# A change to a kernel

A Trainium2 kernel in raw Bass. Each change is traced through the code before it is run; then its result is given, and at the end why.

## The inputs

From the reference program:

~~~python
D_MODEL = 1024
BATCH = 1
SEQ = 256
DEPTH = 2
MIX_WIDTH = D_MODEL
SSD_HEADS = 8
SSD_HEAD_DIM = 64
SSD_INNER = SSD_HEADS * SSD_HEAD_DIM
SSD_GROUPS = 2
SSD_STATE = 128
SSD_CONV = 4
SSD_CHUNK = 256
SSD_XBC = SSD_INNER + 2 * SSD_GROUPS * SSD_STATE
SC_HEADS = 4
SC_HEAD_DIM = 64
SC_WIDTH = SC_HEADS * SC_HEAD_DIM
SC_CONV = 3
NSA_HEADS = 4
NSA_HEAD_DIM = 64
NSA_WIDTH = NSA_HEADS * NSA_HEAD_DIM
NSA_KV = NSA_HEAD_DIM
CMP_BLOCK = 32
CMP_STRIDE = 16
CMP_HIDDEN = 128
SEL_BLOCK = 64
SEL_TOPK = 16
SEL_LOCAL = 2
WINDOW = 512
Q_BLOCK = 128
ROPE_THETA = 10000.0
D_FF = 2752
FFN_CONV = 3
EPS = 1e-6
NEG = -1e30
FORCE = 1e9
IN_SIZES = (SSD_INNER, SSD_XBC, SSD_HEADS, SC_WIDTH, SC_WIDTH, SC_WIDTH, NSA_WIDTH,
            NSA_KV, NSA_KV, NSA_KV, NSA_KV, NSA_KV, NSA_KV, 3 * NSA_HEADS)
N_IN = sum(IN_SIZES)
GRID_W = 64
CTX_LEN = 256
N_MIXERS = 4
N_MOD = 9
D_FF_2 = 2816
ROPE_BASE = 10000.0
ROPE_DIM = 64
NEG_INF = -1e30
MLA_HEADS = 8
MLA_Q_RANK = 512
MLA_NOPE = 128
def setup_inputs(seed=0):
    out = dict(first_inputs(seed))
    for name, value in second_inputs(seed + 1).items():
        if name != "x":
            out[name + "_2"] = value
    return out
def setup_inputs(seed=0):
    import zlib
    import numpy as np
    out = dict(_drawn_inputs(seed))
    spreads = {}
    factors = {'ssd_d': 5.875,
     'ssd_norm_w': 3.509,
     'cmp_k_pos': 8.0,
     'cmp_v_pos': 8.0,
     'ffn_norm_w': 3.17,
     'ffn_conv_b': 3.16,
     'final_norm_w': 2.776,
     'mod_b_2': 2.872,
     'norm_g_2': 8.0,
     'final_norm_g_2': 2.802,
     'mla_q_norm_2': 8.0,
     'mla_kv_norm_2': 8.0,
     'swa_sink_2': 8.0}
    for name, (base, spread) in spreads.items():
        noise = np.random.default_rng([zlib.crc32(name.encode()), seed]).standard_normal(out[name].shape)
        drawn = base * np.exp(spread * noise) if base else spread * noise
        out[name] = jnp.asarray(drawn.astype(out[name].dtype))
    for name, factor in factors.items():
        out[name] = (out[name] * factor).astype(out[name].dtype)
    return out
~~~

## The kernel

This version passes the check below. Parts that the changes do not touch are left out, as marked.

~~~python
from contextlib import ExitStack
import concourse.bass as bass
import numpy as np
from concourse import mybir
F32 = mybir.dt.float32
F32R = mybir.dt.float32r
ALU = mybir.AluOpType
ACT = mybir.ActivationFunctionType
AXX = mybir.AxisListType.X
P = 128
DM = 1024
KD = DM // P
T = 256
# ... lines 14 to 22 left out
CMP_BLOCK, CMP_STRIDE, N_CMP = 32, 16, 15
# ... lines 24 to 29 left out
MLA_HEADS, SWA_HEADS, SWA_KV = 8, 16, 4
# ... lines 31 to 49 left out
WIDTH = {name: width for name, _, width in STAGES}
# ... lines 51 to 66 left out
for _name, _count, _ in STAGES:
# ... lines 68 to 107 left out
for _k, (_name, _n, _) in enumerate(ORDER):
# ... lines 109 to 127 left out
CONSTS, CONST_W = table([("ident", P), ("tri", 2 * T), ("rot", P), ("cos1", T), ("sin1", T), ("cos2", T), ("sin2", T),
# ... lines 129 to 137 left out
class Chain:
    def __init__(self, eng, sem):
        self.eng, self.sem, self.n = eng, sem, 0
    def __call__(self, ins):
        self.n += 1
        ins.then_inc(self.sem, 1)
        self.eng.wait_ge(self.sem, self.n)
# ... lines 145 to 173 left out
def two_blocks(nc, xT, ctxT, params_d, consts_d, weights, out_d):
    ctx = ExitStack()
    with ctx:
# ... lines 177 to 185 left out
        def S(name):
            if name not in sems:
                sems[name] = ctx.enter_context(nc.semaphore(name))
            return sems[name]
# ... lines 190 to 227 left out
        A = bytes_at[0]
# ... lines 229 to 248 left out
        swr = sb("swr", [P, 2, 2 * T], at=A)
# ... lines 250 to 260 left out
        bank = [ctx.enter_context(nc.psum_tensor(f"bank{b}", [P, 512], F32)) for b in range(8)]
# ... lines 262 to 264 left out
        def con(name, a=0, b=None):
            at, w = CONSTS[name]
            return consts[:, at + a:at + (w if b is None else b)]
# ... lines 268 to 271 left out
        ident = con("ident")
# ... lines 273 to 282 left out
        lat_lo = [sb(f"lat_lo{i}", [P, 3, 512], F32R, at=H + 16384 * i + 10240) for i in range(2)]
        key_rope, at = region(6 * 512, 512)
        pairs = []
        for _ in range(2):
            qn, at = region(at, 2, 512)
            qr, at = region(at, 512)
            qrot, at = region(at, T)
            kn, at = region(at, 2, 512)
            vv, at = region(at, 4, T)
            pairs.append((qn, qr, qrot, kn, vv))
        lat, _ = region(7 * 512 + 3840, 6, 512)
        swP = sb("swP", [P, 2, 2, 512], at=M)
        swPT = sb("swPT", [P, 2, 2, 512], at=M + 8192)
        sq_q, at = region(KD * 2 * T, 8, T)
        sq_qrot, at = region(at, 8, T)
        sq_k, at = region(at, SWA_KV, 512)
        sq_v, at = region(at, 4, T)
        def latent_low(k):
# ... lines 301 to 308 stand in the diff
        def h_of(N):
            return h_wide if N > T else h_thin
        def raw_of(k, shifted=False):
            if k == KD - 1:
                return raw_end if shifted else raw_last
            return [x[:, k, :] for x in raw_in]
        def hidden(half, N):
            return half[:, :].rearrange("p (n t) -> p n t", t=N)
        def mod(l, c, k, s):
            q = (l * N_MOD + c) * KD + k
            return modT[:, q, s:s + 1]
        def ctx_scaled(k):
            return sil[:, k % 2, k // 2 % 2 * T:k // 2 % 2 * T + T]
        def part_bank(m, s):
            return bank[6] if (m, s) == (KD - 2, 1) else bank[4] if s else bank[4 + m % 2]
        mla_out_bank = bank[2][:, :]
        swa_out_bank = bank[0][:, 0:T]
        def out_bank(m):
            return bank[(0, 2, 3, 4, 5, 6, 0, 2)[m]]
        def token_sum(b):
            return bank[7][:, 4 * b:4 * b + 4]
        rstd_spread = bank[7][:, T:2 * T]
        def head_sum(b):
            return bank[1][:, 4 * b:4 * b + 4]
        head_rstd = bank[1][:, T:2 * T]
        def in_bank(j):
            return bank[(j + 1) % 2 if j < 9 else 0]
        halves = (slice(0, 64), slice(64, P))
        def compressed(u):
            return bank[1][:, 0:2 * N_CMP] if u else bank[2][:, T:T + 2 * N_CMP]
        def nsa_unit(u):
            i, b = u // 2, u % 2
# ... lines 341 to 346 stand in the diff
        @block.sync
        def _(sp):
            for q in (0, 2, 3):
                sp.dma_start(res[:, 2 * q:2 * q + 2, 0:T], xT[:, 2 * q:2 * q + 2, :]).then_inc(S(f"x_in{q}"), 16)
            sp.sem_inc(S("raw_free"), RAW)
            for k, (name, n, width) in enumerate(ORDER):
                if (name, n) == ("l0_in", IN_ORDER[3]):
                    sp.dma_start(params[:, KD:PARAM_W], params_d[:, KD:PARAM_W]).then_inc(S("params_in"), 16)
                if (name, n) == ("l0_in", IN_ORDER[4]):
                    sp.dma_start(consts[:, P:CONST_W], consts_d[:, P:CONST_W]).then_inc(S("consts_in"), 16)
                if (name, n) == ("l0_out", 0):
                    sp.dma_start(res[:, :, T:2 * T], ctxT).then_inc(S("ctx_in"), 16)
                sp.wait_ge(S("raw_free"), k + 1)
                slot = raw_slot(name, n)
                src = weights[name][n]
                if name == "mod":
                    src = weights[name][n * P:(n + 1) * P].rearrange("q p k -> q (p k)")
# ... lines 364 to 372 left out
        def _(pool):
# ... lines 374 to 402 left out
        def _(pe):
            tally = Tally()
            take = tally.take
            def mm(out, lhsT, rhs, start, stop):
                return nc.tensor.matmul(out, lhsT, rhs, start=start, stop=stop, skip_group_check=True)
# ... lines 408 to 435 left out
            def cols(w, a, n=P):
                return both(w, slice(None), slice(a, a + n))
# ... lines 438 to 450 left out
            def keep_clock(n):
                for _ in range(n):
# ... lines 453 to 488 left out
            def norm_by_stream():
# ... lines 490 to 492 left out
                def one(s):
                    at = slice(s * T, (s + 1) * T)
# ... lines 495 to 501 left out
            def first_norm():
# ... lines 503 to 505 left out
                def one(_):
# ... lines 507 to 523 left out
            def first_panels(name, order, ready, sums, sums_at=4):
                ws = {}
                for s in order:
                    at = slice(s * T, (s + 1) * T)
                    for n in range(2):
                        for k in range(KD):
# ... lines 530 to 533 left out
                            for half in range(2):
                                last = mm3(bank[2 * n + half][:, at], cols(ws[n], (half * KD + k) * P),
                                           both(h_wide, slice(None), k, at), k == 0, k == KD - 1)
# ... lines 537 to 540 left out
            def project_by_stream(name, ready):
# ... lines 542 to 544 left out
                for n in range(KD // 2):
                    w = panel(name, n)
                    for s, at in ((0, slice(0, T)), (1, slice(T, 2 * T))) if n == KD // 2 - 1 else ((0, slice(0, 2 * T)),):
                        for t in range(2):
# ... lines 549 to 554 left out
                            for k in range(0 if m else MLA_OUT_BEGUN, KD):
                                if m == 0:
                                    ready(k)
                                last = mm3(o[:, at], cols(w, (t * KD + k) * P), both(h, slice(None), k, at),
# ... lines 559 to 566 left out
            def down_by_stream(name, mid_base):
# ... lines 568 to 570 left out
                def tile(m, w, k, at, s=0):
                    return mm3(part_bank(m, s)[:, at], cols(w, k * P), both(f, slice(None), k, at), k == 0, k == HALF_FF - 1)
                ws = []
                for m in range(KD):
# ... lines 575 to 577 left out
                    for k in range(HALF_FF):
                        if m == 0 and k in (0, HALF_FF - 1):
                            pe.wait_ge(S("ff_mid"), mid_base + HALF_FF - (0 if k else 1))
                        last = tile(m, ws[m], k, slice(0, 2 * T if m < KD - 2 else T))
                    last.then_inc(S("panels_used" if m < KD - 2 else "part_done"), 1)
                for m in (KD - 2, KD - 1):
                    if m == KD - 1:
                        pe.wait_ge(S("res_done"), b + KD - 1)
                    for k in range(HALF_FF):
                        last = tile(m, ws[m], k, slice(T, 2 * T), 1)
# ... lines 588 to 591 left out
            def project(name, N, ready):
                b = take("res_done", KD)
                h = h_of(N)
                for n in range(KD // 2):
                    w = panel(name, n)
                    for t in range(2):
# ... lines 598 to 600 left out
                        for k in range(0 if m else SWA_OUT_BEGUN, KD):
                            if m == 0:
                                ready(k)
                            last = mm3(bank[4 + t][:, 0:N] if m else swa_out_bank, cols(w, (t * KD + k) * P),
                                       both(h, slice(None), k), k == 0, k == KD - 1)
                        last.then_inc(S("panels_used" if t else "half_panel"), 1)
            def down(name, N, mid_base):
# ... lines 608 to 611 left out
                for n in [panel_at(name, step) for step in range(KD * per)]:
# ... lines 613 to 616 left out
                    for k in range(HALF_FF):
# ... lines 618 to 622 left out
                        else:
                            last = mm3(bank[4 + m % 2][:, 0:N], cols(w, k * P), both(f, slice(None), at), *edges)
                    last.then_inc(S("panels_used"), 1)
            def up(name, count, N, sem, ready=None, first=0):
                b = take(sem, count)
                h = h_of(N)
                for n in range(first, count):
                    w = panel(name, n)
                    if n >= 2:
                        pe.wait_ge(S(sem), b + n - 1)
                    for half in range(2):
                        o = bank[2 * (n % 2) + half][:, 0:N]
                        for k in range(KD):
                            if ready and n == half == 0:
                                ready(k)
                            last = mm3(o, cols(w, (half * KD + k) * P), both(h, slice(None), k), k == 0, k == KD - 1)
# ... lines 639 to 694 left out
            def mixers(l):
# ... lines 696 to 703 left out
                for k in range(KD):
# ... lines 705 to 709 left out
                    for tb in range(2):
                        o, x = bank[2 + tb][:, 0:T], both(h, slice(None), k, slice(tb * P, (tb + 1) * P))
# ... lines 712 to 754 left out
                def in_steps(a, b):
                    for i in range(a, b):
# ... lines 757 to 761 left out
                        last = mm3(in_bank(j)[:, t * T:(t + 1) * T], cols(held[0], (t * KD + k) * P),
                                   both(h, slice(None), k), k == 0, k == KD - 1)
# ... lines 764 to 776 left out
                for i, t in enumerate((U_KCVC, U_KS, U_Q, U_Q + 1)):
                    last = mm(bank[2 + i // 2][:, (i % 2) * T:(i % 2 + 1) * T], con("rot"), U[:, t, PAD:UW], True, True)
# ... lines 779 to 785 left out
                tri = con("tri").rearrange("p (b t) -> p b t", b=2)
# ... lines 787 to 801 left out
                for i in range(CMP_BLOCK // 2):
                    for c in range(2):
                        rows, at = 64 * c + 32 * (i % 2), (16 * c + i) * N_CMP
                        last = mm(bank[6][rows:rows + 32, 0:P], tpos[:, at:at + 32], ws[c][:, i * P:(i + 1) * P], i < 2, i >= 14)
# ... lines 806 to 808 left out
                def scores(u):
                    i, _, qs, W = nsa_unit(u)
# ... lines 811 to 816 left out
                    for r in range(2):
                        for h2, rows in enumerate(halves):
                            mm(bank[2 + h2][:, r * W:(r + 1) * W], krq[rows, 2 + i, qs], krq[rows, r ^ h2, 0:W], True, True)
# ... lines 820 to 856 left out
                def head_pair(t):
# ... lines 858 to 861 left out
                    for kb, to, at in ((0, slice(0, T), slice(0, T)), (1, slice(P, T), slice(T, 384))):
                        for h2, rows in enumerate(halves):
                            hh = 2 * t + h2
                            last = mm(o[rows, to], xdt[:, kb, hh * 64:(hh + 1) * 64], p[:, h2, at], kb == 0, kb == 1)
                    last.then_inc(S("ssd_y"), 1)
                def flips(u):
                    _, b, _, _ = nsa_unit(u)
# ... lines 869 to 883 left out
                def product(u):
                    _, b, _, _ = nsa_unit(u)
                    pe.wait_ge(S("nsa_turned"), n0 + u + 1)
                    o = bank[6 + u % 2]
                    for h2, rows in enumerate(halves):
                        mm(o[rows, 0:P], vc[:, :], nPCT[0:N_CMP, h2, :], True, False)
                    for c in range(2 * b + 2):
                        branch, kb = divmod(c, b + 1)
                        for h2, rows in enumerate(halves):
                            last = mm(o[rows, 0:P], tm[:, kb, 8 + 64 * branch:72 + 64 * branch],
# ... lines 894 to 898 left out
                def out_part(n, ks):
                    for t in range(2):
                        for k in ks:
# ... lines 902 to 906 left out
                            last = mm3(out_bank(2 * n + t)[:, 0:T], cols(ws[n], (t * KD + k) * P), both(h, slice(None), k),
# ... lines 908 to 978 left out
            for i, n in ((2, 1), (3, 3)):
                w = panel("mla_down", n)
                pe.wait_ge(S("lat_evac"), i - 1)
                for t in range(2 if n < 3 else 1):
                    for k in range(KD):
                        last = mm3(bank[2 * (i % 2) + t][:, :], cols(w, (t * KD + k) * P), both(h, slice(None), k),
                                   k == 0, k == KD - 1)
                last.then_inc(S("panels_used"), 1)
            b, a, c = take("norm_sq", 4), take("sq_added", 2), take("rms_done", 1)
            pe.wait_ge(S("rms_done"), c)
            pe.wait_ge(S("norm_sq"), b + 4)
            pe.wait_ge(S("sq_added"), a + 2)
            for b4 in range(4):
                blk = slice(b4 * P, (b4 + 1) * P)
                mm(bank[7][:, 4 * b4:4 * b4 + 4], sq_sum[:, blk], inv[512][:, 0:4], True, False)
                last = mm(bank[7][:, 4 * b4:4 * b4 + 4], sq[:, 1, blk], inv[512][:, 0:4], False, True)
            last.then_inc(S("norm_sum"), 1)
            pe.wait_ge(S("lat_evac"), 4)
            mm(bank[4][:, 0:T], con("rot"), key_rope[:, 0:T], True, True).then_inc(S("rotated"), 1)
# ... lines 998 to 1005 stand in the diff
                for k in range(K):
                    wh, wl = cols(w, at0 + k * P)
                    mm(o, wh, lat_hi[:, src + k, :], k == 0, False)
                    mm(o, wl, lat_hi[:, src + k, :], False, False)
                for k in range(K):
                    if p == 0 and t in (0, 4):
                        pe.wait_ge(S("q_low" if t else "kv_low"), k + 1)
                    last = mm(o, cols(w, at0 + k * P)[0], latent_low(src + k), False, k == K - 1)
                return last
            def pair_keys(p):
                w = panel(f"mla_pair{p}", 1)
                if p == 0:
# ... lines 1018 to 1025 stand in the diff
                        b4 = 2 * (t - 2) + tb
                        o, blk = pair_bank(p, t)[:, tb * T:(tb + 1) * T], slice(b4 * P, (b4 + 1) * P)
                        for k in range(2):
                            wh, wl = cols(w, 512 + k * T, T)
                            mm(o, lat_hi[:, 4 + k, blk], wh, k == 0, False)
                            mm(o, lat_hi[:, 4 + k, blk], wl, False, False)
                            last = mm(o, latent_low(4 + k)[:, blk], wh, False, k == 1)
                    last.then_inc(S("pair_tile" if t == 2 else "panels_used"), 1)
            def pair_queries(p, scores=None):
                w = panel(f"mla_pair{p}", 0)
                if p == 0:
                    pe.wait_ge(S("q_high"), 4)
                for t in range(4, 7):
# ... lines 1039 to 1048 stand in the diff
                if u:
                    pe.wait_ge(S("lat_max"), u)
                if b == 0:
                    pe.wait_ge(S("pair_rope"), p + 1)
                for h2 in range(2):
                    mm(bank[h2][:, 0:W], qn[:, h2, q], kn[:, h2, 2 * T - W:2 * T], True, False)
                if b < 2:
                    for h2, rows in enumerate(halves):
                        mm(bank[h2][:, 0:T], qrot[rows, q], key_rope[rows, 0:T], False, False)
                for h2, rows in enumerate(halves):
                    last = mm(bank[h2][:, W - T:W], qr[rows, q], key_rope[rows, T:2 * T], False, True)
                last.then_inc(S("lat_scored"), 1)
            def lat_flips(u):
                W = lat_unit(u)[3]
                for h2 in range(2):
                    pe.wait_ge(S("lat_probs"), 2 * u + h2 + 1)
                    if u:
                        pe.wait_ge(S("lat_turned"), 2 * u + h2 - 1)
# ... lines 1067 to 1070 left out
            def lat_products(u):
                p, b, _, W = lat_unit(u)
                vv, nk = pairs[p % 2][4], W // P
# ... lines 1074 to 1080 left out
                last.then_inc(S("lat_prod"), 1)
            def mla_out_ready(k):
                pe.wait_ge(S("lat_low"), 4 * (k // 2) + 4)
            def mla_out_begin(a, b):
                w = panel("mla_o", 0)
                for k in range(a, b):
                    mla_out_ready(k)
                    mm3(mla_out_bank, cols(w, k * P), both(h, slice(None), k), k == 0, False)
            pair_keys(0)
            pair_queries(0)
            pair_keys(1)
            pe.wait_ge(S("key_rope"), 1)
            lat_scores(0)
            pair_queries(1, lambda: lat_scores(1))
            for u in range(16):
                lat_flips(u)
                if u >= 14:
# ... lines 1098 to 1105 stand in the diff
                    pair_queries(u // 4 + 1)
            sums = project_by_stream("mla_o", mla_out_ready)
# ... lines 1108 to 1119 stand in the diff
                if u == 0:
                    pe.wait_ge(S("swa_evac"), 6)
                    pe.wait_ge(S("swa_rope"), 4)
                elif u >= 2:
                    pe.wait_ge(S("swa_max"), u - 1)
                if u == 12:
                    pe.wait_ge(S("swa_rope"), 5)
                for a, x in ((0, sq_qrot), (T, sq_q)):
                    for h2, rows in enumerate(heads):
                        last = mm(bank[2 * (u % 2) + h2][:, a:a + T], x[rows, i, q],
                                  sq_k[rows, i // 4 * 2 + (i // 2 % 2 ^ h2), a:a + T], True, True)
                last.then_inc(S("swa_scored"), 1)
            for n in range(7):
                w = panel_part("swa_qkv", n, 0)
                if 2 <= n <= 4:
                    pe.wait_ge(S("swa_evac"), n - 1)
                if n == 0:
                    for k in range(KD):
# ... lines 1138 to 1140 left out
                        for t in range(2):
                            last = mm3(bank[0][:, t * T:(t + 1) * T], cols(w, (t * KD + k) * P),
                                       both(h, slice(None), k, slice(0, T)), k == t == 0, k == KD - 1)
                        if k == 4:
                            sums(1)
                for t in range(2) if n else ():
                    if n < 4:
                        for k in range(KD):
                            if n == 1 and t == 0 and k == KD // 2:
                                panel("swa_qkv", n)
                            last = mm3(bank[n % 2][:, t * T:(t + 1) * T], cols(w, (t * KD + k) * P),
                                       both(h, slice(None), k, slice(0, T)), k == 0, k == KD - 1)
                    elif n < 6:
                        if t:
                            continue
                        for k in range(KD):
                            if n == 4:
                                ready(1, k)
                            last = mm3(bank[2 * (n % 2)][:, :], cols(w, k * P), both(h, slice(None), k),
                                       k == 0, k == KD - 1)
                    else:
                        for tb in range(2):
                            c = 2 * t + tb
                            if c == 2:
                                swa_scores(0)
                                swa_scores(1)
                            elif c == 3:
                                swa_scores(2)
# ... lines 1169 to 1182 stand in the diff
                        pe.wait_ge(S("swa_turned"), 2 * u + h2 - 1)
                    pe.wait_ge(S("swa_probs"), 2 * u + h2 + 1)
                    for c in range(4):
                        last = nc.tensor.transpose(bank[4 + h2][:, c * P:(c + 1) * P],
                                                   swP[:, u % 2, h2, c * P:(c + 1) * P], ident)
                    last.then_inc(S("swa_flips"), 1)
            def swa_products(u):
                i, _, _, heads = swa_unit(u)
                pe.wait_ge(S("swa_turned"), 2 * u + 2)
                if u == 0:
                    pe.wait_ge(S("swa_evac"), 7)
                elif u >= 2:
                    pe.wait_ge(S("swa_low"), u - 1)
                for c in range(4):
                    for h2, rows in enumerate(heads):
                        last = mm(bank[6 + u % 2][rows, 0:P], sq_v[:, c, i // 2 * 64:(i // 2 + 1) * 64],
                                  swPT[:, u % 2, h2, c * P:(c + 1) * P], c == 0, c == 3)
# ... lines 1200 to 1202 left out
            def swa_out_begin(a, b):
                w = panel("swa_o", 0)
                for k in range(a, b):
                    swa_out_ready(k)
                    mm3(swa_out_bank, cols(w, k * P), both(h_thin, slice(None), k), k == 0, False)
# ... lines 1208 to 1223 left out
        def _(act):
# ... lines 1225 to 1277 left out
            def second_high(i):
                part, half = divmod(i, 2)
                s = half_slot("l1_in", 1)
                if part == 0:
# ... lines 1282 to 1284 left out
                    at = slice(half * KD // 2 * P, (half + 1) * KD // 2 * P)
                    run(w_hi[s][:, at], raw[raw_slot("l1_in", 1)][:, at], ACT.Copy)
                else:
                    if half == 0:
                        act.wait_ge(S(f"landed{raw_slot('l1_in', 2)}"), landed_value("l1_in", 2))
                    ks = slice(half * KD // 2, (half + 1) * KD // 2)
# ... lines 1291 to 1294 left out
            def res_square(N, layers=False):
# ... lines 1296 to 1298 left out
                one, _ = square_apart(KD, lambda k: res[:, k, 0:N], N, 7)
# ... lines 1300 to 1333 left out
            def enter(after, tools, shift, first=True, x_done=None, c_half=None):
                _, part, root = tools
                b = take("norm_scaled", 2 * KD)
                def tile(n):
                    s, k = divmod(n, KD)
                    at = slice(s * T, (s + 1) * T)
# ... lines 1340 to 1374 left out
            def first_input():
                slot, s = raw_slot("l0_in", 0), half_slot("l0_in", 0)
                for i in range(4):
# ... lines 1378 to 1382 left out
                    at = slice(*FRONT[i])
# ... lines 1384 to 1533 left out
            def mixers(l):
# ... lines 1535 to 1578 left out
                def condition(i):
                    if l == 0:
                        rows = cond[:, :, :].rearrange("p s (q k) -> p s q k", k=KD)
                        act.wait_ge(S("cond_spread"), i + 1)
                        for j in range(4):
                            k, s = divmod(4 * i + j, 2)
                            last = run(rows[:, s, :, k], bank[7][:, j * P:(j + 1) * P], ACT.Silu, scale=float(DM))
# ... lines 1586 to 1654 left out
                def copies(u):
                    W = nsa_unit(u)[3]
# ... lines 1657 to 1663 left out
                def out(u):
                    i, _, qs, _ = nsa_unit(u)
                    act.wait_ge(S("nsa_prod"), n0 + u + 1)
                    run(nsa_y[:, i, qs], bank[6 + u % 2][:, 0:P], ACT.Copy).then_inc(S("nsa_out"), 1)
# ... lines 1668 to 1670 left out
                square_y, _ = square_apart(4, lambda k: yss[:, k, :], T, 1)
# ... lines 1672 to 1742 left out
            square_q, _ = square_apart(4, lambda k: bank[2 - k // 2 * 2 + k % 2][:, :], 2 * T, 7)
# ... lines 1744 to 1762 left out
            panel_done("mla_down", 3)
            run(key_rope, bank[2][:, :], ACT.Copy).then_inc(S("lat_evac"), 1)
            high("mla_pair0", 0)
            act.wait_ge(S("norm_sum"), take("norm_sum", 0))
            run(q_scale[:, 0, :], bank[7][:, 0:16].rearrange("p (b c) -> p b c", b=4)[:, :, 0], ACT.Sqrt,
                bias=eps[:, :]).then_inc(S("rms_done"), 1)
            def pair_evac(p, tiles):
                qn, qr, qrot, kn, vv = pairs[p % 2]
                dst = [kn[:, 0, :], kn[:, 1, :], vv[:, 0:2, :], vv[:, 2:4, :], qn[:, 0, :], qn[:, 1, :], qr]
                for t in tiles:
                    if t in (3, 6):
                        panel_done(f"mla_pair{p}", 1 if t == 3 else 0)
                    else:
                        act.wait_ge(S("pair_tile"), 5 * p + t + (1 if t < 3 else 0))
                    src = pair_bank(p, t)[:, :]
                    if t in (2, 3):
                        src = src.rearrange("p (a t) -> p a t", a=2)
# ... lines 1780 to 1785 stand in the diff
                _, b, _, W = lat_unit(u)
                s = stat[:, u % 2, :]
                act.wait_ge(S("lat_max"), u + 1)
                p = latP[:, u % 2, h2, 0:W]
                run(p, p, ACT.Exp, bias=s[:, 2 + h2:3 + h2], scale=q_scale[:, 1, b:b + 1],
                    accum_out=s[:, 4 + h2:5 + h2]).then_inc(S("lat_exp"), 1)
            def lat_copy(u, h2):
                W = lat_unit(u)[3]
                if u:
                    act.wait_ge(S("lat_prod"), u)
                act.wait_ge(S("lat_flips"), 2 * u + h2 + 1)
                run(latPT[:, h2, 0:W], bank[4 + h2][:, 0:W], ACT.Copy).then_inc(S("lat_turned"), 1)
            def lat_exps(u):
                lat_exp(u, 0)
                lat_exp(u, 1)
            def lat_high(u):
                p, _, q, _ = lat_unit(u)
# ... lines 1803 to 1805 left out
            pair_evac(0, range(7))
            pair_evac(1, range(4))
            lat_exps(0)
            pair_evac(1, (4,))
            lat_exps(1)
            pair_evac(1, (5, 6))
            for u in range(16):
# ... lines 1813 to 1819 left out
                if u in (4, 8):
                    lat_exps(u + 2)
                    pair_evac(u // 4 + 1, range(7))
                if u in (9, 10):
                    high("mla_o", u - 9)
            lat_high(15)
            tools = square_by_stream()
            for n in range(3):
                high(*(("mla_o", n + 2) if n < 2 else ("m0b_up0", 0)))
                tools[0](2 * n)
                tools[0](2 * n + 1)
            enter("m0b_up0", tools, (0, 6), first=False)
            ffn2_wide("m0b", "m1a_up0", (1, 0))
            def swa_panel(n):
                panel_done("swa_qkv", n)
                if n < 4:
                    last = run(sq_q[:, 2 * n:2 * n + 2, :], bank[n % 2][:, :].rearrange("p (a t) -> p a t", a=2), ACT.Copy)
                elif n < 6:
                    last = run(sq_k[:, 2 * (n - 4), :], bank[2 * (n % 2)][:, :], ACT.Copy)
                else:
                    for t in range(2):
# ... lines 1841 to 1846 stand in the diff
            for n in range(2, 6):
                swa_panel(n)
            nc.scalar.preload_act_table(ACT.Exp)
            def swa_exps(u):
                s = stat[:, u % 2, :]
                act.wait_ge(S("swa_max"), u + 1)
                if u >= 2:
                    act.wait_ge(S("swa_flips"), 2 * u - 2)
                for h2 in range(2):
                    run(swP[:, u % 2, h2, :], swS[:, u % 2, h2, :], ACT.Exp, bias=s[:, 2 + h2:3 + h2], scale=0.125,
                        accum_out=s[:, 4 + h2:5 + h2])
                run(s[:, 6:8], s[:, 12:14], ACT.Exp).then_inc(S("swa_exp"), 1)
            def swa_copies(u):
                for h2 in range(2):
                    act.wait_ge(S("swa_flips"), 2 * u + h2 + 1)
                    if u >= 2:
                        act.wait_ge(S("swa_prod"), u - 1)
                    run(swPT[:, u % 2, h2, :], bank[4 + h2][:, :], ACT.Copy).then_inc(S("swa_turned"), 1)
            def swa_high(u):
                i, _, q, _ = swa_unit(u)
# ... lines 1867 to 1882 left out
        def _(dve):
# ... lines 1884 to 1895 left out
            def front_low(name, i):
# ... lines 1897 to 1902 left out
                s, at = half_slot(name, 0), slice(*FRONT_HALVES[i])
# ... lines 1904 to 1955 left out
            def mod_gain(l, j):
                q = (l * N_MOD + 3 * j + 1) * KD
                g = par("mod_norm", (3 * l + j) * KD, (3 * l + j + 1) * KD).unsqueeze(2).to_broadcast([P, KD, 2])
# ... lines 1959 to 2001 left out
            def enter(after, gate_of, gain, shift, landed, first=True, x_done=None, c_half=None):
# ... lines 2003 to 2005 left out
                def add(k, s):
                    at = slice(s * T, (s + 1) * T)
# ... lines 2008 to 2013 left out
                def scaled(n):
                    s, k = divmod(n, KD)
                    at = slice(s * T, (s + 1) * T)
                    V.scalar_tensor_tensor(normed_f[:, k, at], res[:, k, at], gain(k, s), rstd[:, at], ALU.mult,
                                           ALU.mult).then_inc(S("norm_scaled"), 1)
                def split_low(n):
                    s, k = divmod(n, KD)
                    at = slice(s * T, (s + 1) * T)
# ... lines 2022 to 2059 left out
            def normed(K, N, src, dst, gain, sem):
                rms(K, N)
                for k in range(K):
                    V.scalar_tensor_tensor(dst(k), src(k), gain(k), rstd[:, 0:N], ALU.mult,
                                           ALU.mult).then_inc(S(sem), 1)
# ... lines 2065 to 2102 left out
            def ffn1(l, after):
# ... lines 2104 to 2134 left out
                def tile(n, ahead):
# ... lines 2136 to 2141 left out
                    else:
                        r = rstd[:, 0:T].unsqueeze(1).to_broadcast([P, 2, T])
# ... lines 2144 to 2178 left out
            def down_to_streams(name, after):
# ... lines 2180 to 2183 left out
                def split_low(n):
                    k, at = n % KD, slice(T, 2 * T) if n < KD else slice(0, T)
# ... lines 2186 to 2317 left out
            def rope(out, x, rot, cos, sin, n, sem, work):
                r = work[:, 0, 0:n * T].rearrange("p (a t) -> p a t", a=n)
                c = cos.unsqueeze(1).to_broadcast([P, n, T]) if n > 1 else cos.unsqueeze(1)
                s = sin.unsqueeze(1).to_broadcast([P, n, T]) if n > 1 else sin.unsqueeze(1)
                link(V.tensor_tensor(r, rot, s, ALU.mult))
                x2 = work[:, 1, 0:n * T].rearrange("p (a t) -> p a t", a=n)
                link(V.tensor_tensor(x2, x, c, ALU.mult))
                V.tensor_tensor(out, r, x2, ALU.add).then_inc(S(sem), 1)
                dve.wait_ge(S(sem), take(sem, 1) + 1)
            def mixers(l):
# ... lines 2328 to 2341 left out
                def dt_biased():
                    dve.wait_ge(S("in_evac"), e + 1)
                    b2 = par(f"dt_bias{l}").unsqueeze(1).to_broadcast([P, 2, HEADS])
                    link(V.tensor_tensor(x.rearrange("p (b h) -> p b h", b=2), tm[:, :, 0:HEADS], b2, ALU.add))
                    V.scalar_tensor_tensor(dtw[:, 0, :], x, -1.0, x, ALU.mult, ALU.max).then_inc(S("dt_raw"), 1)
                def dt_soft():
# ... lines 2348 to 2358 left out
                    e2 = ea[:, :].unsqueeze(1).to_broadcast([P, 2, HEADS])
# ... lines 2360 to 2364 left out
                def turned(x, bank_at):
                    r = bank[bank_at][:, :].rearrange("p (a t) -> p a t", a=2)
                    sin = turns[:, 0, :].unsqueeze(1).to_broadcast([P, 2, T])
                    cos = turns[:, 1, :].unsqueeze(1).to_broadcast([P, 2, T])
# ... lines 2369 to 2373 left out
                def turning():
                    dve.wait_ge(S("consts_in"), 16)
                    V.tensor_tensor(turns[:, 0, :], con("sin1"), rstd_of, ALU.mult)
                    link(V.tensor_tensor(turns[:, 1, :], con("cos1"), rstd_of, ALU.mult))
                def queries():
                    rs, xs = turned(U[:, U_Q:U_Q + 2, PAD:UW], 3)
                    link(V.tensor_tensor(krq[:, 2:4, :], rs, xs, ALU.add))
                def keys():
                    dve.wait_ge(S("rotated"), l + 1)
                    rs, xs = turned(U[:, U_KCVC:U_KS + 1:2, PAD:UW], 2)
# ... lines 2384 to 2394 left out
                def key_tiles(rs, xs):
# ... lines 2396 to 2399 left out
                    for c, kv in enumerate((kvr, kvv)):
                        tok = kv[:, :].rearrange("p (n j) -> p j n", j=CMP_STRIDE)
                        for half in range(2):
                            i = slice(8 * half, 8 * half + 8)
                            ps = par(f"pos{l}", 16 * c, 16 * c + 16)[:, i].unsqueeze(2).to_broadcast([P, 8, N_CMP])
# ... lines 2405 to 2431 left out
                def scale_in(j):
                    n = IN_ORDER[j]
                    panel_done(f"l{l}_in", n)
                    x = (rstd_squared if j == 9 else rstd_of).unsqueeze(1).to_broadcast([P, 2, T])
# ... lines 2436 to 2474 left out
                for h2, rows in enumerate(halves):
                    V.tensor_copy(kc[rows, h2, :], bank[6][rows, 160:160 + N_CMP])
# ... lines 2477 to 2484 left out
                causal = con("causal").rearrange("p (b t) -> p b t", b=2)
                cadd = con("cmp_add").rearrange("p (b t) -> p b t", b=2)
                keep = con("cmp_keep").rearrange("p (b t) -> p b t", b=2)
                tri = con("tri").rearrange("p (b t) -> p b t", b=2)
# ... lines 2489 to 2501 left out
                def probs(u):
                    dve.wait_ge(S("nsa_exp"), n0 + u + 1)
                    s, q, W = stat[:, u % 2, :], u % 2, nsa_unit(u)[3]
                    i, b, _, _ = nsa_unit(u)
# ... lines 2506 to 2525 left out
                def mats(t):
                    dve.wait_ge(S("ssd_exp"), d + t + 1)
                    p = decays[t % 2][:, :, :]
                    c = cbT[:, t // 2, :].unsqueeze(1).to_broadcast([P, 2, 384])
                    V.tensor_tensor(p, p, c, ALU.mult).then_inc(S("ssd_mat"), 1)
                def out(t):
                    dve.wait_ge(S("ssd_y"), d + t + 1)
                    if t == 2:
                        dve.wait_ge(S("in_evac"), e + 9)
                    link(V.scalar_tensor_tensor(yss[:, t, :], xc[:, t, :], par(f"d_skip{l}", t, t + 1),
                                                bank[6 + t % 2][:, 0:T], ALU.mult, ALU.add))
                    V.tensor_tensor(yss[:, t, :], yss[:, t, :], U[:, U_Z + t, PAD:UW], ALU.mult).then_inc(S("ssd_out"), 1)
# ... lines 2538 to 2545 left out
                for tb in range(2):
                    dve.wait_ge(S("x_turned"), 2 * l + tb + 1)
                    d8 = dt.rearrange("p (b h) -> p b h", b=2)[:, tb, :].unsqueeze(2).to_broadcast([P, HEADS, 64])
# ... lines 2549 to 2613 left out
            low("mla_pair0", 1)
            panel_done("mla_down", 3)
            def latent_split(k, hi, n, sem):
                dve.wait_ge(S(hi), n + 1)
                V.tensor_tensor(latent_low(k), lat[:, k, :], lat_hi[:, k, :].bitcast(F32), ALU.subtract).then_inc(S(sem), 1)
            for k in range(2):
                latent_split(4 + k, "kv_high", k, "kv_low")
            low("mla_pair0", 0)
            for k in range(4):
                latent_split(k, "q_high", k, "q_low")
            dve.wait_ge(S("rotated"), LAYERS + 1)
            rope(key_rope[:, 0:T].unsqueeze(1), key_rope[:, 0:T].unsqueeze(1), bank[4][:, 0:T].unsqueeze(1), con("cos2"),
                 con("sin2"), 1, "key_rope", sq)
            dve.wait_ge(S("rms_done"), take("rms_done", 1) + 1)
            link(V.reciprocal(q_scale[:, 0, :], q_scale[:, 0, :]))
            V.tensor_scalar(q_scale[:, 1, :], q_scale[:, 0, :], 192 ** -0.5, None, ALU.mult)
            V.tensor_scalar(q_scale[:, 2, :], q_scale[:, 0, :], -(192 ** -0.5), None, ALU.mult)
# ... lines 2631 to 2638 stand in the diff
                dve.wait_ge(S("lat_scored"), u + 1)
                s = stat[:, u % 2, :]
                for h2 in range(2):
                    ins = V.tensor_tensor_reduce(latP[:, u % 2, h2, 0:W], bank[h2][:, 0:W], sq_sum[:, 0:W], 1.0, -3e38,
                                                 ALU.add, ALU.max, s[:, h2:h2 + 1])
                link(ins)
                V.tensor_scalar(s[:, 2:4], s[:, 0:2], q_scale[:, 2, b:b + 1], None, ALU.mult).then_inc(S("lat_max"), 1)
            def lat_probs(u):
                W = lat_unit(u)[3]
                dve.wait_ge(S("lat_exp"), 2 * u + 2)
                s = stat[:, u % 2, :]
                link(V.reciprocal(s[:, 6:8], s[:, 4:6]))
                for h2 in range(2):
                    p = latP[:, u % 2, h2, 0:W]
                    V.tensor_scalar(p, p, s[:, 6 + h2:7 + h2], None, ALU.mult).then_inc(S("lat_probs"), 1)
            def lat_low(u):
                p, _, q, _ = lat_unit(u)
# ... lines 2656 to 2659 left out
            pair_rope(0)
# ... lines 2661 to 2664 left out
            for u in range(16):
# ... lines 2666 to 2674 left out
                if u in (0, 5, 9):
                    pair_rope(u // 4 + 1)
            lat_low(15)
            hp = take("half_panel", KD // 2 - 1)
            for n in range(KD // 2 - 1):
                dve.wait_ge(S("half_panel"), hp + n + 1)
                add_tile(2 * n, 2 * T, (0, 5), None if n else mla_out_bank)
                panel_done("mla_o", n)
                add_tile(2 * n + 1, 2 * T, (0, 5))
                low(*(("mla_o", n + 2) if n < 2 else ("m0b_up0", 0)))
            parts = take("part_done", 3)
            def landed(k, s):
                if s and k == KD - 1:
                    panel_done("mla_o", KD // 2 - 1)
                else:
                    dve.wait_ge(S("part_done"), parts + 2 * s + k - (KD - 2) + 1)
            enter("m0b_up0", (0, 5), lambda k, s: mod(0, 7, k, s), (0, 6), landed, first=False)
# ... lines 2692 to 2708 stand in the diff
                link(V.tensor_tensor(xs, plain[:, :, 0:T], con("cos2").unsqueeze(1).to_broadcast([P, 2, T]), ALU.mult))
                V.tensor_tensor(swapped[low_rows, :, 0:T], rs[high_rows, :, :], xs[high_rows, :, :], ALU.add)
                V.tensor_tensor(swapped[high_rows, :, 0:T], rs[low_rows, :, :], xs[low_rows, :, :], ALU.add)
                V.tensor_tensor(plain[:, :, 0:T], rs, xs, ALU.add).then_inc(S("swa_rope"), 1)
                dve.wait_ge(S("swa_rope"), take("swa_rope", 1) + 1)
            for n in range(4, 6):
                low("swa_qkv", n)
                swa_rope(n - 4)
            window = con("window").rearrange("p (b t) -> p b t", b=2)
            V.tensor_copy(sq[:, :, 0:T], window)
            link(V.memset(sq[:, :, T:2 * T], 0.0))
            swa_rope(2)
            low("swa_qkv", 6)
            swa_keys()
            low("swa_o", 0)
            swa_rope(3)
            def swa_max(u):
                i, b, _, _ = swa_unit(u)
# ... lines 2727 to 2743 left out
            def swa_low(u):
                i, _, q, _ = swa_unit(u)
# ... lines 2746 to 2786 left out
def constants():
# ... lines 2788 to 2796 left out
    put("rot", (i[:, None] ^ 32) == i[None, :])
# ... lines 2798 to 2818 left out
def kernel(**inputs):
# ... lines 2820 to 2826 left out
    def rows(v):
# ... lines 2828 to 2833 left out
    for l in range(LAYERS):
# ... lines 2835 to 2851 left out
        put(f"dt_bias{l}", rows(a["ssd_dt_bias"][l]))
        put(f"a_log{l}", rows(a["ssd_a_log"][l]))
# ... lines 2854 to 2881 left out
    put("sink", rows(a["swa_sink_2"][0]))
# ... lines 2883 to 2887 left out
    for p in range(4):
        hs = (2 * p, 2 * p + 1)
        qn = [uq[:, :, x, :128].transpose(1, 0, 2).reshape(P, -1) for x in hs]
        qr = [np.concatenate([uq[:, :, x, 128:] for x in hs], -1).transpose(1, 0, 2).reshape(P, -1)]
        kn = [ukv[:, :, x, :128].transpose(1, 0, 2).reshape(P, -1) for x in hs]
        vv = [np.concatenate([ukv[:, :, x, 128:] for x in hs], -1).transpose(1, 0, 2).reshape(P, -1)]
        panels.append(np.concatenate(qn + qr, axis=1))
# ... lines 2895 to 2907 left out
    for name, count, width, _ in STREAM:
# ... lines 2909 to 2913 left out
    two_blocks(nc, t["x"], t["ctx"], t["params"], t["consts"], {n: t["w_" + n] for n, _, _, _ in STREAM}, out)
# ... lines 2915 to 2917 left out
~~~

## The check

Each version is built for the chip and then run in the instruction-level simulator with its race detector on. The run must end, and the outputs must be finite and agree with the reference within bounds. A version can fail by a data race, a semaphore race, a deadlock, NaN or inf, wrong values, a read of memory that it has not written, or a refusal by the build. The simulator fills memory that was never written with NaN and refuses most reads of bytes that still belong to an earlier tile.

## Change 1, to the kernel above

~~~diff
--- before.py
+++ after.py
@@ -301,8 +301,8 @@
             return lat_lo[k // 3][:, k % 3, :]
         def pair_bank(p, t):
             return bank[2 + (7 * p + t) % 2]
-        def rot_bank(p):
-            return pair_bank(p, 6) if p else bank[5]
+        def pair_turned(p):
+            return pairs[p % 2][2]
         def lat_unit(u):
             p, b = u // 4, u % 4
             return p, b, slice(b * P, (b + 1) * P), 512 if b < 2 else T
@@ -341,6 +341,10 @@
             return i, b, slice(b * P, (b + 1) * P), (b + 1) * P
         def swa_unit(u):
             return u // 2, u % 2, slice(u % 2 * P, (u % 2 + 1) * P), halves
+        def swapped_rows(queue, out, x, sem):
+            for to in range(4):
+                a, b = slice(32 * to, 32 * to + 32), slice(32 * (to ^ 1), 32 * (to ^ 1) + 32)
+                queue.dma_start(out(a), x(b)).then_inc(S(sem), 16)
         def streams(n):
             return [(s, s * T) for s in range(n // T)]
         block = ctx.enter_context(nc.Block())
@@ -998,8 +1002,6 @@
             def tile_free(p, t):
                 if 7 * p + t >= 2:
                     pe.wait_ge(S("pair_evac"), 7 * p + t - 1)
-                if p >= 2 and t == 1:
-                    pe.wait_ge(S("pair_rope"), p)
             def pair_tile(p, t, w, K, at0, src):
                 tile_free(p, t)
                 o = pair_bank(p, t)[:, :]
@@ -1018,8 +1020,6 @@
                     pe.wait_ge(S("kv_high"), 2)
                 for t in range(2):
                     pair_tile(p, t, w, 2, t * T, 4).then_inc(S("pair_tile"), 1)
-                    if p == 1 and t == 0:
-                        pair_rot(0)
                 for t in range(2, 4):
                     tile_free(p, t)
                     for tb in range(2):
@@ -1039,10 +1039,6 @@
                     pair_tile(p, t, w, 4, (t - 4) * 512, 0).then_inc(S("pair_tile" if t < 6 else "panels_used"), 1)
                     if scores and t == 4:
                         scores()
-            def pair_rot(p):
-                _, qr, _, _, _ = pairs[p % 2]
-                pe.wait_ge(S("pair_evac"), 7 * p + 7)
-                mm(rot_bank(p)[:, 0:T], con("rot"), qr[:, 0:T], True, True).then_inc(S("pair_rot"), 1)
             def lat_scores(u):
                 p, b, q, W = lat_unit(u)
                 qn, qr, qrot, kn, _ = pairs[p % 2]
@@ -1098,8 +1094,6 @@
                     mla_out_begin(*((0, 2) if u == 14 else (2, MLA_OUT_BEGUN)))
                 if u + 2 < 16:
                     lat_scores(u + 2)
-                if u in (0, 5, 9):
-                    pair_rot(u // 4 + 1)
                 lat_products(u)
                 if u in (4, 8):
                     pair_keys(u // 4 + 1)
@@ -1108,12 +1102,9 @@
             sums = ffn2_wide("m0b", sums)
             sums = ffn2_wide("m1a", sums)
             ready = stream_input((0, 1))
-            def rotate(g):
-                if g >= 2:
-                    pe.wait_ge(S("swa_rope"), g - 1)
+            def rotate_keys():
                 for t in range(2):
-                    turn = mm(bank[4 + g % 2][:, t * T:(t + 1) * T], con("rot"),
-                              sq_q[:, 2 * g + t, :] if g < 4 else sq_k[:, 2 * t, 0:T], True, True)
+                    turn = mm(bank[4][:, t * T:(t + 1) * T], con("rot"), sq_k[:, 2 * t, 0:T], True, True)
                 turn.then_inc(S("swa_rot"), 1)
             def swa_scores(u):
                 i, _, q, heads = swa_unit(u)
@@ -1169,14 +1160,11 @@
                             for k in range(KD):
                                 if c == 0 and k == 2:
                                     pe.wait_ge(S("swa_evac"), 6)
-                                    rotate(4)
+                                    rotate_keys()
                                 last = mm3(bank[6 + t][:, tb * T:(tb + 1) * T],
                                            both(h, slice(None), k, slice(c * P, (c + 1) * P)), cols(w, k * T, T),
                                            k == 0, k == KD - 1)
                 last.then_inc(S("panels_used"), 1)
-                if 2 <= n <= 5:
-                    pe.wait_ge(S("swa_evac"), n - 1)
-                    rotate(n - 2)
             def swa_flips(u):
                 for h2 in range(2):
                     if u:
@@ -1780,6 +1768,9 @@
                     run(dst[t], src, ACT.Copy).then_inc(S("pair_evac"), 1)
                     if t == 3 and p < 3:
                         high(f"mla_pair{p + 1}", 1)
+                    if t == 6:
+                        act.wait_ge(S("pair_evac"), 7 * p + 7)
+                        swapped_rows(act, lambda rows: pair_turned(p)[rows, :], lambda rows: qr[rows, 0:T], "pair_swapped")
                     if t == 6 and p < 3:
                         high(f"mla_pair{p + 1}", 0)
             def lat_exp(u, h2):
@@ -1841,6 +1832,10 @@
                         last = run(sq_v[:, 2 * t:2 * t + 2, :], bank[6 + t][:, :].rearrange("p (a t) -> p a t", a=2),
                                    ACT.Copy)
                 last.then_inc(S("swa_evac"), 1)
+                if n < 4:
+                    act.wait_ge(S("swa_evac"), n + 1)
+                    swapped_rows(act, lambda rows: sq_qrot[rows, 2 * n:2 * n + 2, :],
+                                 lambda rows: sq_q[rows, 2 * n:2 * n + 2, :], "swa_swapped")
                 if n < 6:
                     high(*(("swa_qkv", n + 2) if n < 5 else ("swa_o", 0)))
             ffn2_wide("m1a", "swa_qkv", (1, 3), x_done=lambda: swa_panel(0), c_half=lambda: swa_panel(1))
@@ -2631,8 +2626,8 @@
             link(V.memset(sq_sum[:, :], 0.0))
             def pair_rope(p):
                 qn, qr, qrot, kn, vv = pairs[p % 2]
-                dve.wait_ge(S("pair_rot"), p + 1)
-                rope(qrot.unsqueeze(1), qr[:, 0:T].unsqueeze(1), rot_bank(p)[:, 0:T].unsqueeze(1), con("cos2"),
+                dve.wait_ge(S("pair_swapped"), 64 * (p + 1))
+                rope(qrot.unsqueeze(1), qr[:, 0:T].unsqueeze(1), qrot.unsqueeze(1), con("cos2"),
                      con("sin2"), 1, "pair_rope", sq)
             def lat_max(u):
                 _, b, _, W = lat_unit(u)
@@ -2692,17 +2687,16 @@
             ffn2_wide("m0b", 0, 8, "m1a_up0", (1, 0))
             ffn2_wide("m1a", 1, 2, "swa_qkv", (1, 3), x_done=lambda: low("swa_qkv", 2), c_half=lambda: low("swa_qkv", 3))
             def swa_rope(g):
-                dve.wait_ge(S("swa_rot"), g + 1)
-                rot = bank[4 + g % 2][:, :].rearrange("p (a t) -> p a t", a=2)
-                rope(sq_qrot[:, 2 * g:2 * g + 2, :], sq_q[:, 2 * g:2 * g + 2, :], rot, con("cos2"), con("sin2"), 2,
-                     "swa_rope", swr)
+                dve.wait_ge(S("swa_swapped"), 64 * (g + 1))
+                turned = sq_qrot[:, 2 * g:2 * g + 2, :]
+                rope(turned, sq_q[:, 2 * g:2 * g + 2, :], turned, con("cos2"), con("sin2"), 2, "swa_rope", swr)
             def swa_keys():
                 low_rows, high_rows = halves
                 plain, swapped = sq_k[:, 0:SWA_KV:2, :], sq_k[:, 1:SWA_KV:2, :]
                 dve.wait_ge(S("swa_evac"), 6)
                 V.tensor_copy(swapped[low_rows, :, T:2 * T], plain[high_rows, :, T:2 * T])
                 V.tensor_copy(swapped[high_rows, :, T:2 * T], plain[low_rows, :, T:2 * T])
-                dve.wait_ge(S("swa_rot"), 5)
+                dve.wait_ge(S("swa_rot"), 1)
                 rot = bank[4][:, :].rearrange("p (a t) -> p a t", a=2)
                 rs, xs = (swr[:, i, :].rearrange("p (a t) -> p a t", a=2) for i in range(2))
                 V.tensor_tensor(rs, rot, con("sin2").unsqueeze(1).to_broadcast([P, 2, T]), ALU.mult)
~~~

### Trace

**Step 1. The hunks in order.**
- `rot_bank` is replaced by `pair_turned(p)`, the `qrot` buffer of pair slot p % 2.
- `swapped_rows` is new. It issues four DMAs of 32 partitions on a given queue, each adding 16 to one semaphore.
- `tile_free` loses its `pair_rope` wait. `pair_rot` and its calls (after tile 0 of p = 1, and at u = 0, 5, 9) are gone.
- `rotate(g)` becomes `rotate_keys()`, on bank 4 only. The rotations for g = 0..3 and their waits are gone from PE.
- `pair_evac` on ACT issues `swapped_rows` after t = 6, from `qr` to `qrot`, on `pair_swapped`.
- `swa_panel` on ACT issues `swapped_rows` for n = 0..3, from `sq_q` to `sq_qrot`, on `swa_swapped`.
- `pair_rope` waits `pair_swapped` >= 64(p+1). `swa_rope` waits `swa_swapped` >= 64(g+1). `swa_keys` waits `swa_rot` >= 1.

**Step 2. Is the permutation the same?** The constant is `(i[:, None] ^ 32) == i[None, :]`, so output row i takes row i ^ 32. `swapped_rows` gives rows 0-31 from 32-63, 32-63 from 0-31, 64-95 from 96-127 and 96-127 from 64-95. The four trips agree with XOR 32, and signs stay in `sin2` as before. Shapes are [32, 256] for a pair and [32, 2, 256] for swa on both sides. SBUF to SBUF from the ACT queue is a plain copy that HWDGE allows.

**Step 3. Does the DMA read finished data?** A DMA issued on ACT is not ordered behind ACT's writes by issue. The code has `act.wait_ge(S("pair_evac"), 7 * p + 7)` after seven evacuations per pair: 7 for p = 0, 14 for p = 1, 28 for p = 3. For swa, `act.wait_ge(S("swa_evac"), n + 1)` follows the (n+1)-th increment. Both sources are landed.

**Step 4. Is `rope` safe in place?** Its first operation reads `rot` (now `qrot`) into `work[:, 0]` and is linked. The second, also linked, reads `x`. Only then does the add write `out`. The read of `qrot` has completed by its `link`.

**Step 5. Can `qrot` be overwritten while PE reads it?** For p = 2, ACT reaches `pair_evac(2, range(7))` at u = 4 after `lat_exps(6)`. That needs `lat_max` 7, hence `lat_scored` 7, hence scores 0 and 1 (the last readers of pair 0's `qrot`) complete. At p = 3, `lat_exps(10)` similarly covers u = 4 and 5. `qr` is protected by the same chain.

**Step 6. Can the pair wait be met by another pair's increments?** Pair 0 adds four times 16 = 64, and the DVE wait is 64. Pair 1's DMAs come after `lat_exps(1)` on ACT, which needs scores 0. Those have `if b == 0: pe.wait_ge(S("pair_rope"), p + 1)`, so `pair_rope(0)` has already consumed 64. Pair 2 follows `lat_exps(6)`, so scores 4 and `pair_rope` >= 2 precede it. Pair 3 follows `lat_exps(10)`, so scores 8 and `pair_rope` >= 3 precede it. Only one group of four is ever in flight, and the wait asks for the total.

**Step 7. The removed bank waits.** The wait at p >= 2, t == 1 guarded bank 2 + (7p+1) % 2, which held the rotation of pair p−1 (tile index 7p−1, same parity). Nothing is rotated into it now. Bank 5 is likewise free of the pair 0 rotation. Tile evacuations still gate each `pair_bank` through `pair_evac`.

**Step 8. `rotate_keys` and the counts around it.** PE increments `swa_rot` once, and DVE waits for 1. DVE issues `swa_rope(0..2)` and then `swa_keys`, so `swa_rope` reaches 4 as `swa_scores(0)` wants, and `swa_rope(3)` gives 5 for u = 12. Flips on bank 4 come after scores 0, so after the keys' rotation is read. No cycle shows: the DMAs wait only for evacuations that ACT itself has issued.

**Step 9. Can the swa wait be met by other groups' increments?** ACT calls `swa_panel(0)` as `x_done` and `swa_panel(1)` as `c_half`, both inside `ffn2_wide("m1a", ...)`. Then comes `for n in range(2, 6): swa_panel(n)`. Groups:
- n = 0 issues 4 × 16, total 64.
- n = 1 issues 4 × 16, total 128.
- n = 2 and 3 bring it to 192 and 256.

Between group 0 and group 1 ACT waits for `panel_done("swa_qkv", 1)` and `swa_evac` >= 2. Neither depends on `swa_swapped`. Its only waiter is DVE in `swa_rope`, which DVE first reaches after `ffn2_wide`, `low("swa_qkv", 4)` and so on. PE for n = 1 has no wait on `swa_rope`; the removed `rotate` held PE's only dependence on the ropes in these panels. So the DMAs of group 1 can be issued while those of group 0 are unfinished, and nothing then makes them wait.

**Step 10. Does queue order rescue it?** All eight DMAs are on ACT. The Trainium skill's page "DMA: Bandwidth & Descriptors" says completion is not FIFO per issuing engine, and that two in-flight DMAs sharing a semaphore can satisfy a threshold before the earlier one has landed. With `swa_swapped` >= 64, three DMAs of group 0 (48) plus one of group 1 (16) meet the wait. DVE would then read a quarter of `sq_qrot[:, 0:2, :]` that is not yet written, and its add could race the late DMA. The same holds for `swa_rope(1)` at 128 against group 2, and `swa_rope(2)` at 192 against group 3. Only the last wait, at 256, asks for everything. The finding stands on every schedule in the sense of ordering: no edge separates group 1's increments from the wait at 64.

**Step 11. Remaining place: earlier writes to `sq_qrot`.** DMA now writes `sq_qrot` during the m1a entry, sooner than DVE did. Which buffers share those bytes in that period is in lines left out, so no verdict rests on it.

**Step 12. Weighing.** The pair half holds, because `lat_scores` waits on `pair_rope` before the next group can be issued. The swa half has no such edge: up to four groups share one counter, with thresholds at partial totals. In actual simulated times group 0 probably lands long before DVE waits, so values would likely be right. A detector of ordering should still object to the wait on `swa_swapped` at 64, which group 0's or group 1's increments can meet. The associated data race on `sq_qrot` has the same cause and ranks behind it. The forecast is a semaphore race.

Verdict before the run: it fails with a semaphore race (chance of passing: 13 in 100).

### Result

The version failed with a semaphore race.

~~~text
SemaphoreRace: DVE (I-23220) waits for semaphore $226 swa_swapped >= 64, which can be met by Activation (I-18458) (incremented it to 16), Activation (I-18459) (incremented it to 32), Activation (I-18460) (incremented it to 48), Activation (I-18461) (incremented it to 64) and also by Activation (I-18496) (incremented it to 144), Activation (I-18497) (incremented it to 160), Activation (I-18498) (incremented it to 176), Activation (I-18499) (incremented it to 192): on hardware the wait may pass after either.
~~~

## Trying a fix

Steps 9 and 10 found this. DVE's wait at 64 belongs to `swa_rope(0)`. I-18458 to I-18461 are group 0; I-18496 to I-18499, reaching 144 to 192, are group 2. Each group must follow its predecessor's landing; step 6 clears the pair half.

~~~diff
--- before.py
+++ after.py
@@ -1835,4 +1835,6 @@
                 if n < 4:
                     act.wait_ge(S("swa_evac"), n + 1)
+                    if n:
+                        act.wait_ge(S("swa_swapped"), 64 * n)
                     swapped_rows(act, lambda rows: sq_qrot[rows, 2 * n:2 * n + 2, :],
                                  lambda rows: sq_q[rows, 2 * n:2 * n + 2, :], "swa_swapped")
~~~

ACT issues group n only after 64n, all that was issued before. Later increments are therefore ordered after those that DVE's wait at 64, 128 or 192 counts. No semaphore is added, and the awaited DMAs need nothing further from another engine, so no cycle arises. The remaining risk is step 11: `sq_qrot` is written earlier than before, over bytes whose former users are in lines left out, and the first message may have hidden a race there. Chance of passing: 82 in 100.

The patched version passed the check.

The run confirms that with ACT's wait for 64, 128 and 192 no race is reported; it was not run on a chip. The patch cures the fault and keeps the change whole. It gives up the overlap of one group's DMAs with the next and with ACT's work behind the wait. "Each group must follow its predecessor's landing" is too strong: a semaphore per group, awaited at 64, would also close it.

## Why change 1 failed

A wait for a count proves that a group landed only if every increment it did not count is ordered after it or after the increments it counted. The Trainium skill's page "DMA: Bandwidth & Descriptors" gives the reason: completion is not FIFO per issuing engine. Before the change, PE, one in-order engine, raised `swa_rot` by one per rotation.

A chip could be harmed, since `rope` could read unlanded rows of `sq_qrot` and a late DMA could overwrite its output.

The trace in hindsight. The forecast of a semaphore race was right. Step 9, with the queue rule in step 10, decided it.

Step 9 is false in one clause if "these panels" means 0 to 3: "the removed `rotate` held PE's only dependence on the ropes in these panels". `rotate` waited on `swa_rope` only for g >= 2, so at n = 4 and 5 and, as `rotate(4)`, at n = 6. There `swa_scores(0)` still waits for `swa_rope` >= 4.

Step 12 names group 1 as the rival; the message names a later group and does not show group 1 as one.

The data race on `sq_qrot` named in steps 10 and 12 is not reported for the patched version. Step 11 rested on left-out lines; the patched version's pass clears that overlay in the simulator only. Step 6's ordering of the pairs is not contradicted: its lines are unchanged in the patched version.

To carry over. When PE or another in-order producer is replaced by DMAs, check each cumulative wait for a later group of DMAs on the same semaphore that can be issued before that wait has passed and before the earlier group is known to have landed. A threshold below the total then proves nothing about which group landed.
